# A change to a kernel

A Trainium2 kernel in Tile for eight cores. Each change is traced through the code before it is run; then its result is given, and at the end why.

## The inputs

From the reference program:

~~~python
D_MODEL = 2048
BATCH = 1
SEQ = 256
DEPTH = 1
RET_HEADS = 8
RET_DK = 128
RET_DV = 256
RET_CHUNK = 128
ROPE_BASE = 10000.0
SWA_Q_HEADS = 16
SWA_KV_HEADS = 4
SWA_HEAD_DIM = 64
SWA_WINDOW = 128
SWA_BLOCK = 128
D_FF = 5632
CONV_WIDTH = 3
RMS_EPS = 1e-6
RET_QK_W = RET_HEADS * RET_DK
RET_V_W = RET_HEADS * RET_DV
SWA_Q_W = SWA_Q_HEADS * SWA_HEAD_DIM
SWA_KV_W = SWA_KV_HEADS * SWA_HEAD_DIM
IN_WIDTHS = (RET_QK_W, RET_QK_W, RET_V_W, RET_V_W, SWA_Q_W, SWA_KV_W, SWA_KV_W, D_MODEL, D_MODEL)
IN_WIDTH = sum(IN_WIDTHS)
IN_SPLITS = tuple(int(s) for s in np.cumsum(IN_WIDTHS)[:-1])
kernel_name = "hybrid_retention_swa_sink_convffn"
_drawn_inputs = setup_float32
def setup_float32(seed: int = 0) -> dict:
    key = jax.random.key(0)
    ks = jax.random.split(key, 16)
    f = jnp.float32
    L = DEPTH
    def nrm(k, shape, scale):
        return jax.random.normal(k, shape, f) * scale
    return {
        "x": jax.random.normal(ks[0], (BATCH, SEQ, D_MODEL), f),
        "g_pre_mix": 1.0 + nrm(ks[1], (L, D_MODEL), 0.02),
        "w_in": nrm(ks[2], (L, D_MODEL, IN_WIDTH), D_MODEL ** -0.5),
        "w_ret_o": nrm(ks[3], (L, RET_V_W, D_MODEL), RET_V_W ** -0.5),
        "w_swa_o": nrm(ks[4], (L, SWA_Q_W, D_MODEL), SWA_Q_W ** -0.5),
        "w_out": nrm(ks[5], (L, D_MODEL, D_MODEL), D_MODEL ** -0.5),
        "swa_sinks": nrm(ks[6], (L, SWA_Q_HEADS), 0.5),
        "g_post_mix": 1.0 + nrm(ks[7], (L, D_MODEL), 0.02),
        "g_pre_ffn": 1.0 + nrm(ks[8], (L, D_MODEL), 0.02),
        "w_up": nrm(ks[9], (L, D_MODEL, 2 * D_FF), D_MODEL ** -0.5),
        "conv_w": nrm(ks[10], (L, CONV_WIDTH, 2 * D_FF), CONV_WIDTH ** -0.5),
        "conv_b": nrm(ks[11], (L, 2 * D_FF), 0.01),
        "w_down": nrm(ks[12], (L, D_FF, D_MODEL), D_FF ** -0.5),
        "g_post_ffn": 1.0 + nrm(ks[13], (L, D_MODEL), 0.02),
    }
def setup_float32(seed=0):
    import zlib
    import numpy as np
    out = dict(_drawn_inputs(seed))
    spreads = {}
    factors = {'swa_sinks': 5.094,
     'g_post_mix': 3.433,
     'g_pre_ffn': 3.452,
     'conv_b': 6.883,
     'g_post_ffn': 4.806}
    for name, (base, spread) in spreads.items():
        noise = np.random.default_rng([zlib.crc32(name.encode()), seed]).standard_normal(out[name].shape)
        drawn = base * np.exp(spread * noise) if base else spread * noise
        out[name] = __import__('jax').numpy.asarray(drawn.astype(out[name].dtype))
    for name, factor in factors.items():
        out[name] = (out[name] * factor).astype(out[name].dtype)
    return out
def setup_inputs():
    return {k: jnp.asarray(v).astype(jnp.bfloat16) for k, v in setup_float32(0).items()}
~~~

## The kernel

This version passes the check below.

~~~python
import ml_dtypes
import numpy as np
import concourse.bass as bass
from concourse import mybir
from concourse.replica_groups import get_hbm_peer
BF = mybir.dt.bfloat16
F32 = mybir.dt.float32
ACT = mybir.ActivationFunctionType
OP = mybir.AluOpType
AX = mybir.AxisListType
RG = [list(range(8))]
EPS = 1e-6
KT = 16
WAXES = ("core_a", "core_b", "hbm")
def input_shard_spec():
    return {
        "w_ret_o": (None, None, WAXES),
        "w_swa_o": (None, None, WAXES),
        "w_out": (None, WAXES, None),
        "w_down": (None, WAXES, None),
    }
def _tables():
    d = 128
    inv = 1.0 / (10000.0 ** (np.arange(0, d, 2, dtype=np.float64) / d))
    n = np.arange(16, dtype=np.float64)[None, :]
    a, b = 16 * inv[:, None] * n, inv[:, None] * n
    trig = np.concatenate(
        [np.concatenate([np.cos(a), f * np.sin(a), np.cos(b), f * np.sin(b)], axis=1) for f in (1.0, -1.0)], axis=0)
    lg = np.log(1.0 - 2.0 ** (-5.0 - np.arange(8, dtype=np.float64)))[None, :]
    return trig.astype(np.float32), lg.astype(np.float32)
def kernel(tc, ins, outs):
    with (
        tc.sbuf_pool(name="wp", bufs=1) as wp,
        tc.sbuf_pool(name="sb", bufs=1) as sb,
        tc.sbuf_pool(name="tp", bufs=3) as tp,
        tc.psum_pool(name="ps", bufs=4) as pm,
        tc.psum_pool(name="pb", bufs=4) as pb,
    ):
        with tc.manual_schedule():
            _body(tc, ins, outs, wp, sb, tp, pm, pb)
def _body(tc, ins, outs, wp, sb, tp, pm, pb):
    nc = tc.nc
    x = ins["x"][0]
    w_in, w_up = ins["w_in"][0], ins["w_up"][0]
    w_ret_o, w_swa_o, w_out, w_down = (ins[n][0] for n in ("w_ret_o", "w_swa_o", "w_out", "w_down"))
    out = outs[0][0]
    V, S, T, G = nc.vector, nc.scalar, nc.tensor, nc.gpsimd
    trig_n, lg_n = _tables()
    d_trig = nc.inline_tensor(trig_n, name="c_trig")
    d_lg = nc.inline_tensor(lg_n, name="c_lg")
    def mm_ps(shape, dtype=F32):
        return pm.tile(shape, dtype, name="mm", tag="mm")
    def sbt(name, shape, dtype=BF, tag=None):
        return sb.tile(shape, dtype, name=name, tag=tag or name)
    def f256(name, shape=(128, 256)):
        return tp.tile(list(shape), F32, name=name, tag="f256", bufs=9)
    def b256(name):
        return tp.tile([128, 256], BF, name=name, tag="b256", bufs=5)
    xs = [sbt(f"x{h}", [128, 2048], tag=f"row{h}") for h in range(2)]
    grow = sbt("grow", [16, 128])
    msk = sbt("msk", [128, 2, 128])
    trig = sbt("trig", [128, 2, 256], F32)
    trt = sbt("trt", [128, 4, 16], F32)
    g3 = sbt("g3", [8, 3, 256])
    idb = sbt("idb", [128, 128])
    sel = sbt("sel", [8, 16, 8])
    blk = sbt("blk", [128, 16, 8], F32)
    idf = sbt("idf", [128, 128], F32)
    ones = sbt("ones", [128, 128], F32)
    nhalf = sbt("nhalf", [128, 1], F32)
    lnb = sbt("lnb", [128, 1], F32)
    sqT, skT = sbt("sqT", [128, 256]), sbt("skT", [128, 2, 256])
    nc.sync.dma_start(out=xs[0][:], in_=x[0:128, :])
    nc.scalar.dma_start(out=grow[:], in_=ins["g_pre_mix"][0].rearrange("(k p) -> k p", p=128))
    nc.scalar.dma_start(out=trt[:], in_=d_trig[:, :].rearrange("p (t n) -> p t n", t=4))
    def keep(t, pattern, base, cm, op, fill=0.0):
        G.affine_select(out=t, in_=t, pattern=pattern, compare_op=op, fill=fill, base=base, channel_multiplier=cm)
    V.memset(idb[:], 1.0)
    keep(idb[:], [[-1, 128]], 0, 1, OP.is_equal)
    V.memset(nhalf[:], -0.5)
    V.memset(msk[:], 0.0)
    V.memset(sel[:], 1.0)
    V.memset(blk[:], 1.0 / 2048)
    V.memset(lnb[:], float(np.log(128.0 ** -0.5)))
    V.memset(skT[:], 0.0)
    V.memset(ones[:], 1.0)
    e1 = [sbt(f"e1_{h}", [128, 8, 384]) for h in range(2)]
    r1 = [sbt(f"r1_{h}", [128, 8, 256]) for h in range(2)]
    h2 = [sbt(f"h2_{h}", [128, 8, 256]) for h in range(2)]
    r2 = [t[:, :, 0:256] for t in e1]
    yo = r1
    pidg = nc.gpsimd.partition_id()
    dec = sbt("dec", [128, 256], F32)
    snk = sbt("snk", [128, 2])
    lg = sbt("lg", [128, 1], F32)
    pid = nc.sync.partition_id()
    odd, odd_v, odd_s = pid % 2, nc.vector.partition_id() % 2, nc.scalar.partition_id() % 2
    odd_t = nc.tensor.partition_id() % 2
    chain = []
    def sync_after(d, a):
        tc.add_manual_dep(d.ins, a.ins.name,
                          mybir.DependencyInfo(mybir.DependencyClass.Sync, mybir.DependencyReason.DATA),
                          reason="transfer order")
    def ld(out, in_, depth=2, after=()):
        d = nc.sync.dma_start(out=out, in_=in_)
        deps = [chain[-depth]] if depth and len(chain) >= depth else []
        for a in (*deps, *after):
            sync_after(d, a)
        chain.append(d)
        return d
    def half_off(s, odd, unit):
        return odd * unit if s == 0 else unit - odd * unit
    def cols(base, width, idx, s):
        return w_in[bass.ds(half_off(s, odd, 1024), 1024), bass.ds(idx * width + base, width)].rearrange(
            "(k p) c -> p k c", p=128)
    wa0 = wp.tile([128, 8, 1024], BF, name="wa0", tag="wa0")
    wa1 = wp.tile([128, KT, 512], BF, name="wa1", tag="wa1")
    wa2 = wp.tile([128, KT, 512], BF, name="wa2", tag="wa2")
    wa3 = wp.tile([128, KT, 256], BF, name="wa3", tag="wa3")
    w_ro = wp.tile([128, 16, 256], BF, name="w_ro")
    w_so = wp.tile([128, 8, 256], BF, name="w_so")
    w_o = wp.tile([128, 2, 2048], BF, name="w_o")
    kvh = pid // 2
    w_sq, w_kv, w_k, w_q = wa0[:, :, 0:256], wa0[:, :, 256:384], wa0[:, :, 384:640], wa0[:, :, 640:896]
    w_vs, w_g, w_gr, w_gs = wa1[:, :, 0:256], wa2[:, :, 0:256], wa2[:, :, 256:512], wa3[:]
    for s in range(2):
        nc.sync.dma_start(out=xs[1][:, s * 1024:(s + 1) * 1024], in_=x[128:256, bass.ds(half_off(s, odd, 1024), 1024)])
        if s == 0:
            ld(w_sq, cols(6144, 256, kvh, 0), 0)
            ld(wa0[:, :, 256:320], cols(7168, 64, kvh, 0), 0)
            ld(wa0[:, :, 320:384], cols(7424, 64, kvh, 0), 0)
    ld(w_k, cols(1024, 256, kvh, 0), 0)
    ld(w_q, cols(0, 256, kvh, 0), 4)
    for base, w in ((2048, w_vs), (4096, w_g), (7680, w_gr), (9728, w_gs)):
        for s in range(2):
            ld(w[:, s * 8:s * 8 + 8, :], cols(base, 256, pid, s), 2 if base < 6144 else 3)
    sd = nc.sync.dma_start
    crow = sbt("crow", [44, 128])
    consts, crows = [], []
    gb = sbt("gb", [128, 3, 256])
    gpost, gpre, gpost2 = (gb[:, i, :] for i in range(3))
    for i, n in enumerate(("g_post_mix", "g_pre_ffn", "g_post_ffn")):
        sd(out=g3[:, i, :], in_=ins[n][0].rearrange("(g c) -> g c", c=256))
    xr = [sbt(f"xr{h}", [128, 256]) for h in range(2)]
    for h in range(2):
        consts.append(lambda h=h: sd(out=xr[h][:], in_=x[bass.ds(pid * 16 + h * 128, 16), :].rearrange(
            "a (g c) -> a g c", g=8)))
    for src, nj, o in ((ins["conv_w"][0], 3, 0), (ins["conv_b"], 1, 33)):
        for s in range(2):
            r0 = o + s * 5 * nj
            crows.append(lambda src=src, nj=nj, s=s, r0=r0: nc.gpsimd.dma_start(
                out=crow[r0:r0 + 5 * nj, :],
                in_=src[:, bass.ds(pidg * 704 + 5632 * s, 640)].rearrange("j (b p) -> j b p", p=128)))
            r1_ = o + 10 * nj
            crows.append(lambda src=src, nj=nj, s=s, r0=r1_: nc.gpsimd.dma_start(
                out=crow[r0:r0 + nj, s * 64:s * 64 + 64], in_=src[:, bass.ds(pidg * 704 + 5632 * s + 640, 64)]))
    def some_consts(n):
        for _ in range(min(n, len(consts))):
            consts.pop(0)()
    for k0 in (0, 8):
        ld(w_ro[:, k0:k0 + 8, :], w_ret_o[k0 * 128:(k0 + 8) * 128, :].rearrange("(k p) c -> p k c", p=128), 3)
    def out_loads(after):
        ld(w_so[:], w_swa_o.rearrange("(k p) c -> p k c", p=128), 3, after)
        for kb in range(2):
            ld(w_o[:, kb, :], w_out[kb * 128:(kb + 1) * 128, :], 3)
    w_u, w_d = [None] * 3, [None] * 3
    def ffn_loads():
        for i in range(3):
            c0 = (0, 256, 448)[i]
            t = w_u[i] = wp.tile([128, KT, 512], BF, name=f"w_u{i}", tag=f"wa{(0, 2, 1)[i]}")
            nk = 4 if i == 1 else 8
            for k0 in range(0, KT, nk):
                for s in range(2):
                    yield lambda **kw: ld(
                        t[:, k0:k0 + nk, s * 256:s * 256 + 256],
                        w_up[k0 * 128:(k0 + nk) * 128, bass.ds(pid * 704 + (5632 * s + c0), 256)].rearrange(
                            "(k p) c -> p k c", p=128), **{"depth": 16 // nk, **kw})
        for i in range(3):
            t = w_d[i] = wp.tile([128, 2, 2048], BF, name=f"w_d{i}", tag="wa3" if i == 2 else f"w_d{i}")
            for j in range(2):
                kp = 64 if i == 2 and j == 1 else 128
                r0 = (2 * i + j) * 128
                yield lambda **kw: ld(t[0:kp, j, :], w_down[r0:r0 + kp, :], **kw)
    ffn_ld = ffn_loads()
    def load_more(n, after=(), **kw):
        for i in range(n):
            f = next(ffn_ld, None)
            if f is not None:
                f(after=after if i == 0 else (), **kw)
    hT = [sbt(f"hT{h}", [128, KT, 128]) for h in range(2)]
    rbc = sbt("rbc", [128, 256], F32)
    trg = sbt("trg", [128, 2, 256], F32)
    gcol = sbt("gcol", [128, 16], F32)
    rstd, rstdh, rstd8, ssx = (sbt(n, [128, 2], F32) for n in ("rstd", "rstdh", "rstd8", "ss_"))
    ssx = sbt("ssx", [128, 3], F32)
    snkf = sbt("snkf", [128, 2], F32)
    snd = [sbt(f"snd{h}", [128, 384]) for h in range(2)]
    s0, s1 = sbt("s0", [128, 256]), sbt("s1", [128, 128])
    vv = [sbt(f"vv{h}", [128, 256]) for h in range(2)]
    sv = [sbt(f"sv{h}", [128, 2, 64]) for h in range(2)]
    thg = [sbt(f"thg{n}", [128, 2, 2, 128], F32) for n in range(2)]
    def exch(cc, i, dst, src, **kw):
        inc = cc.remote_dma_broadcast_einops(dst, src, remote_sem=cc.sems[i], **kw)
        cc.wait_inc(cc.sems[i], inc, acquire=[dst])
    def allgather(cc, i, dst, src):
        exch(cc, i, dst[:], src[:], repeat="R p f -> S p R f")
    def scatter(cc, sems, dst, src, h):
        exch(cc, sems[h], dst[:, :, h * 128:(h + 1) * 128],
             src[:, h * 1024:(h + 1) * 1024].rearrange("p (g c) -> p g c", g=8), rearrange="R (S a) g c -> S (a g) R c")
    def half_cols(w, nb):
        h, q = nb // 2, nb % 2
        return w.rearrange("p (g h c) -> p h g c", h=2, c=128)[:, h, 4 * q:4 * q + 4, :]
    def tail_cols(w, nb):
        if nb < 2:
            return half_cols(w, nb)
        return w.rearrange("p (g h c) -> p h g c", h=2, c=128)[:, 1, :, (nb - 2) * 64:(nb - 1) * 64]
    fillers = []
    def fill(n):
        while n > 0 and fillers:
            try:
                n -= next(fillers[0])
            except StopIteration:
                fillers.pop(0)
    def drain(g):
        for _ in g:
            pass
        if g in fillers:
            fillers.remove(g)
    prcv = sbt("prcv", [128, 4, 256])
    def half_proj(p, w, h):
        for b in range(w.shape[2] // 128):
            for k in range(8):
                T.matmul(p[:, b, h * 128:(h + 1) * 128], w[:, k, b * 128:(b + 1) * 128], hT[h][:, k, :],
                         start=(k == 0), stop=(k == 7))
    def pair_ps():
        return pb.tile([128, 2, 256], F32, name="hp", tag="big")
    def to_peer(psnd, p, i):
        S.copy(psnd[:, i:i + 1, :], p[:, bass.ds(1 - odd_s, 1), :])
    def own_sum(p, i, t=None):
        t = f256("ps") if t is None else t
        V.tensor_tensor(t[:].unsqueeze(1), p[:, bass.ds(odd_v, 1), :], prcv[:, i:i + 1, :], OP.add)
        return t
    def pair_send(cc, psnd, i, lo, hi):
        for arm in tc.SwitchCoreId([mybir.EngineType.Pool], n=128):
            peer = get_hbm_peer(arm.pa)
            cc.remote_dma(prcv[:, lo:hi, :], psnd[:, lo:hi, :], remote_sem=cc.sems[i], pid=peer.peer_pid,
                          routing_id=peer.peer_routing_id, dma_engine_mask=peer.peer_dma_mask)
        cc.wait_inc(cc.sems[i], 16, acquire=[prcv[:, lo:hi, :]])
    def gates(n, s):
        w = (w_gr, w_gs)[s]
        p = pb.tile([128, 2, 128], F32, name="gp", tag="big")
        for b in range(2):
            for k in range(KT):
                T.matmul(p[:, b, :], w[:, k, b * 128:(b + 1) * 128], hT[n][:, k, :],
                         start=(k == 0), stop=(k == KT - 1))
                if (b, k) != (1, KT - 1):
                    yield 1
        gt = f256("gt", (128, 2, 128))
        V.tensor_tensor(gt[:], p[:], rbc[:, n * 128:(n + 1) * 128].unsqueeze(1).to_broadcast([128, 2, 128]), OP.mult)
        S.activation(thg[n][:, s], gt[:], ACT.Tanh, scale=0.5)
        yield 1
    def rope(p, name):
        a, b = f256("rope_a"), f256("rope_b")
        G.tensor_tensor(a[:], p[:], trg[:, 0, :], OP.mult)
        V.tensor_tensor(b[0:64, :], p[64:128, :], trg[64:128, 1, :], OP.mult)
        V.tensor_tensor(b[64:128, :], p[0:64, :], trg[0:64, 1, :], OP.mult)
        q = sbt(name, [128, 256])
        V.tensor_tensor(q[:], a[:], b[:], OP.add)
        return q
    sw = {}
    def swa_scores(n):
        nk = 128 * (n + 1)
        p = mm_ps([128, 2, 256])
        for j in range(2):
            T.matmul(p[:, j, 0:nk], sqT[:, n * 128:(n + 1) * 128], skT[:, j, 0:nk], start=True, stop=True)
        mk = msk[:].rearrange("p a n -> p (a n)")[:, 256 - nk:256].unsqueeze(1).to_broadcast([128, 2, nk])
        sc = tp.tile([128, 2, 256], F32, name="sc", tag="sm", bufs=4)
        V.scalar_tensor_tensor(sc[:, :, 0:nk], p[:, :, 0:nk], rstd8[:, n:n + 1], mk, OP.mult, OP.add)
        sw[n] = dict(nk=nk, sc=sc)
    def swa_max(n):
        s = sw[n]
        nk, sc = s["nk"], s["sc"]
        m, d, nm = (tp.tile([128, 2], F32, name=i) for i in ("m", "d", "nm"))
        V.tensor_reduce(m[:], sc[:, :, 0:nk], AX.X, OP.max)
        V.tensor_tensor(m[:], m[:], snkf[:], OP.max)
        V.tensor_scalar(nm[:], m[:], -1.0, None, OP.mult)
        V.tensor_tensor(d[:], snkf[:], m[:], OP.subtract)
        e = tp.tile([128, 2, 256], F32, name="e", tag="sm", bufs=4)
        sm, es = (tp.tile([128, 2], F32, name=i) for i in ("smx", "es"))
        for j in range(2):
            S.activation(e[:, j, 0:nk], sc[:, j, 0:nk], ACT.Exp, bias=nm[:, j:j + 1], accum_out=sm[:, j:j + 1])
        S.activation(es[:], d[:], ACT.Exp)
        s.update(e=e, sm=sm, es=es)
    def swa_norm(n):
        s = sw[n]
        nk, e, sm, es = s["nk"], s["e"], s["sm"], s["es"]
        V.tensor_tensor(sm[:], sm[:], es[:], OP.add)
        V.reciprocal(sm[:], sm[:])
        pp = tp.tile([128, 2, 256], BF, name="pp", tag="smb", bufs=4)
        for j in range(2):
            V.tensor_scalar(pp[:, j, 0:nk], e[:, j, 0:nk], sm[:, j:j + 1], None, OP.mult)
        s["pp"] = pp
    def swa_trans(n):
        pp = sw[n]["pp"]
        pt = mm_ps([128, 2, 2, 128], BF)
        for j in range(2):
            for c in range(n + 1):
                T.transpose(pt[:, j, c, :], pp[:, j, c * 128:(c + 1) * 128], idb[:])
        pT = tp.tile([128, 2, 2, 128], BF, name="pT", tag="smb", bufs=4)
        S.copy(pT[:, :, 0:n + 1, :], pt[:, :, 0:n + 1, :])
        sw[n]["pT"] = pT
    def swa_out(n):
        pT = sw[n]["pT"]
        po = mm_ps([128, 2, 128])
        for j in range(2):
            for c in range(n + 1):
                T.matmul(po[:, j, :], sv[c][:].rearrange("p a c -> p (a c)"), pT[:, j, c, :],
                         start=(c == 0), stop=(c == n))
        S.copy(snd[n][0:64, 256:384], po[0:64, 0, :])
        S.copy(snd[n][64:128, 256:384], po[64:128, 1, :])
    rt_ = {}
    def ret_gate(n):
        p = mm_ps([128, 256])
        for k in range(KT):
            T.matmul(p[:], hT[n][:, k, :], w_g[:, k, :], start=(k == 0), stop=(k == KT - 1))
        th, g2 = f256("th"), f256("g2")
        S.activation(th[:], p[:], ACT.Tanh, scale=rstdh[:, n:n + 1])
        V.scalar_tensor_tensor(g2[:], th[:], 1.0, p[:], OP.add, OP.mult)
        rt_.setdefault(n, {}).update(g2=g2)
    def ret_out(n):
        po = mm_ps([128, 256])
        if n == 0:
            T.matmul(po[:], s0[:, 0:128], vv[0][:], start=True, stop=True)
        else:
            T.matmul(po[:], s0[:, 128:256], vv[0][:], start=True, stop=False)
            T.matmul(po[:], s1[:], vv[1][:], start=False, stop=True)
        ss = tp.tile([128, 1], F32, name="ss")
        jk = b256("jk")
        S.activation(jk[:], po[:], ACT.Square, accum_out=ss[:])
        V.tensor_scalar(ss[:], ss[:], 1.0 / 256, EPS, OP.mult, OP.add)
        G.tensor_tensor(ss[:], ss[:], nhalf[:], OP.pow)
        rt_.setdefault(n, {}).update(po=po, ss=ss)
    def ret_scale(n):
        r = rt_[n]
        ss = r["ss"]
        V.tensor_tensor(ss[:], ss[:], rstdh[:, n:n + 1], OP.mult)
        rt = b256("rt")
        V.scalar_tensor_tensor(rt[:], r["po"][:], ss[:], r["g2"][:], OP.mult, OP.mult)
        r["rt"] = rt
    def ret_trans(n):
        rt = rt_[n]["rt"]
        pt = mm_ps([128, 2, 128], BF)
        for c in range(2):
            T.transpose(pt[:, c, :], rt[:, c * 128:(c + 1) * 128], idb[:])
        marks[f"snd{n}"] = V.tensor_copy(snd[n][:, 0:256], pt[:].rearrange("p a c -> p (a c)"))
    mxs, marks = {}, {}
    def mix_in(n):
        pr = mm_ps([128, 2, 128])
        for b in range(2):
            for k in range(16):
                T.matmul(pr[:, b, :], w_ro[:, k, b * 128:(b + 1) * 128],
                         e1[n][:, k // 2, (k % 2) * 128:(k % 2 + 1) * 128], start=(k == 0), stop=(k == 15))
                if (b, k) != (1, 15):
                    yield 1
        m1 = f256("m1", (128, 2, 128))
        V.scalar_tensor_tensor(m1[:], thg[n][:, 0], 1.0, pr[:], OP.add, OP.mult)
        yield 1
        mxs[n] = mx = tp.tile([128, 2, 128], BF, name="mx", tag="b256", bufs=5)
        m2 = f256("m2", (128, 2, 128))
        for b in range(2):
            psw = mm_ps([128, 128])
            for k in range(8):
                T.matmul(psw[:], w_so[:, k, b * 128:(b + 1) * 128],
                         e1[n][:, k, 256:384], start=(k == 0), stop=(k == 7))
                if k < 7:
                    yield 1
            V.scalar_tensor_tensor(m2[:, b], thg[n][:, 1, b], 1.0, psw[:], OP.add, OP.mult)
            V.tensor_tensor(mx[:, b], m1[:, b], m2[:, b], OP.add)
            yield 1
    def mix_out(cc, n):
        mx = mxs[n]
        part = sbt(f"part{n}", [128, 2048], tag=f"row{n}")
        jobs = [(nb, i) for nb in range(4) for i in range(2)]
        pws = {}
        def mm(j, kb):
            nb, i = j
            if j not in pws:
                pws[j] = pb.tile([128, 2, 128], F32, name="big", tag="big")
            T.matmul(pws[j][:], mx[:, kb, :], half_cols(w_o[:, kb, :], nb)[:, i * 2:i * 2 + 2, :],
                     start=(kb == 0), stop=(kb == 1))
        for j in jobs[:3]:
            mm(j, 0)
        for j in jobs:
            nb, i = j
            if j not in pws:
                mm(j, 0)
            mm(j, 1)
            o = part[:, (nb * 4 + i * 2) * 128:(nb * 4 + i * 2 + 2) * 128].rearrange("p (g c) -> p g c", c=128)
            if i == 0:
                V.tensor_scalar(o, pws[j][:], 0.5, None, OP.mult)
            else:
                marks[f"ev{n}{nb}"] = S.activation(o, pws[j][:], ACT.Copy, scale=0.5)
            if nb % 2 and i:
                scatter(cc, (2 + 2 * n, 3 + 2 * n), r1[n], part, nb // 2)
            yield
    blkm = blk[:].rearrange("p a g -> p (a g)")
    def rowsum(src):
        py = mm_ps([128, 256])
        for r in range(8):
            T.matmul(py[:], idb[:], src[:, r, :], start=(r == 0), stop=(r == 7))
        return py
    def rowstat(src, on_dve=False):
        jk = b256("jk2")
        ss = tp.tile([128, 1], F32, name="ss2")
        rs = tp.tile([128, 1], F32, name="rs2")
        if on_dve:
            V.scalar_tensor_tensor(jk[:], src, 1.0, src, OP.mult, OP.mult, accum_out=ss[:])
        else:
            S.activation(jk[:], src, ACT.Square, accum_out=ss[:])
        yield rs
        pss = mm_ps([128, 1])
        T.matmul(pss[:], blkm, ss[:], start=True, stop=True)
        V.tensor_scalar(rs[:], pss[:], EPS, None, OP.add)
        G.tensor_tensor(rs[:], rs[:], nhalf[:], OP.pow)
        yield rs
    x2 = [sbt(f"x2_{n}", [128, 256], F32) for n in range(2)]
    def norm1(cc, n):
        py = rowsum(r1[n])
        st = rowstat(py[:])
        next(st)
        t = f256("t1")
        V.tensor_tensor(t[:], py[:], gpost, OP.mult)
        yield
        rs = next(st)
        yield
        V.scalar_tensor_tensor(x2[n][:], t[:], rs[:], xr[n][:], OP.mult, OP.add)
        st = rowstat(x2[n][:], True)
        next(st)
        yield
        rs = next(st)
        yield
        hh = b256("hh")
        V.scalar_tensor_tensor(hh[:], x2[n][:], rs[:], gpre, OP.mult, OP.mult)
        yield
        pt = mm_ps([128, 2, 128], BF)
        for c in range(2):
            T.transpose(pt[:, c, :], hh[:, c * 128:(c + 1) * 128], idb[:])
        s2 = sbt(f"s2_{n}", [128, 256])
        marks[f"ag{n}"] = (V.tensor_copy if n else S.copy)(
            s2[:].rearrange("p (b g a) -> p b g a", b=2, g=8), pt[:].rearrange("p b (a g) -> p b g a", g=8))
        allgather(cc, 6 + n, h2[n], s2)
        yield
    ust = sbt("us", [128, 11, 258], tag="us")
    us = [ust[:, b, :] for b in range(11)]
    aT = [sbt(f"aT{h}", [128, 6, 128]) for h in range(2)]
    cc_ = sbt("ccol", [128, 44], F32)
    warm = sbt("warm", [128, 1], F32)
    eps = sbt("eps", [128, 1], F32)
    G.memset(eps[:], EPS)
    def ccol(j, b):
        if b < 10:
            c = (j * 5 if j < 3 else 33) + b % 5 + (b // 5) * (15 if j < 3 else 5)
        else:
            c = 30 + j if j < 3 else 43
        return cc_[:, c:c + 1]
    cvs, pend, hold = {}, [], [False]
    def later(f):
        pend.append(f)
        if not hold[0]:
            let_go()
    def let_go(n=99):
        for _ in range(min(n, len(pend))):
            pend.pop(0)()
    def up_block(n, b):
        if b < 10:
            c = b % 5
            t = w_u[c // 2]
            o = (64 if c == 4 else (c % 2) * 128) + (b // 5) * 256
        else:
            t, o = w_u[2], 192
        p = pb.tile([128, 128], F32, name="up", tag="big")
        for k in range(KT):
            g, cb_ = k // 2, k % 2
            T.matmul(p[:], t[:, k, o:o + 128], h2[n][:, :, cb_ * 128 + g * 16:cb_ * 128 + g * 16 + 16],
                     start=(k == 0), stop=(k == KT - 1))
            if k == 7:
                yield
        o = n * 128
        S.copy(us[b][:, o + 2:o + 130], p[:])
        c0, c1, c2 = (tp.tile([128, 128], F32, name=i, tag="f128", bufs=16) for i in ("c0", "c1", "c2"))
        S.activation(c0[:], p[:], ACT.Identity, scale=ccol(2, b), bias=ccol(3, b))
        cvs[n, b] = c2
        def conv():
            V.scalar_tensor_tensor(c1[:], us[b][:, o + 1:o + 129], ccol(1, b), c0[:], OP.mult, OP.add)
            V.scalar_tensor_tensor(c2[:], us[b][:, o:o + 128], ccol(0, b), c1[:], OP.mult, OP.add)
        later(conv)
    def up_gen(n, b):
        m = 128 if b < 5 else 64
        if b < 5:
            yield from up_block(n, b + 5)
            yield
            yield from up_block(n, b)
            cg, cv = cvs[n, b + 5][:], cvs[n, b][:]
        else:
            yield from up_block(n, 10)
            cm = cvs[n, 10]
            cv, cg = cm[0:64, :], cm[64:128, :]
        ge = tp.tile([128, 128], F32, name="ge", tag="f128", bufs=16)
        def glu():
            S.activation(ge[0:m, :], cg, ACT.Gelu_apprx_tanh)
            V.tensor_tensor(aT[n][0:m, b, :], ge[0:m, :], cv, OP.mult)
        later(glu)
        yield
    def up_pairs(n, *bs):
        for b in bs:
            yield from up_gen(n, b)
    def run(g, n=99):
        for _ in range(n):
            try:
                next(g)
            except StopIteration:
                return
    pds = {}
    def ffn_down(n, nbs, late_kb=6):
        if n not in pds:
            pds[n] = sbt(f"pard{n}", [128, 2048], tag=f"row{n}")
        parts = 2 if (n, nbs) == (1, (3,)) else 1
        ng = 4 // parts
        jobs = [(nb, i) for nb in nbs for i in range(parts)]
        pws = {}
        def mm(j, kb):
            if j not in pws:
                pws[j] = pb.tile([128, ng * 128], F32, name="big", tag="big")
            w = w_d[kb // 2][:, kb % 2, :]
            w = tail_cols(w, j[0]) if n else w[:, j[0] * 512:(j[0] + 1) * 512].rearrange("p (g c) -> p g c", c=128)
            g, c = w.shape[1] // parts, w.shape[2]
            T.matmul(pws[j][:].rearrange("p (g c) -> p g c", c=c), aT[n][:, kb, :], w[:, j[1] * g:(j[1] + 1) * g, :],
                     start=(kb == 0), stop=(kb == 5))
        if late_kb < 6:
            for j in jobs:
                for kb in range(late_kb):
                    mm(j, kb)
            yield
        if n == 0:
            for j in jobs[:2]:
                for kb in range(late_kb, 5):
                    mm(j, kb)
        for i, j in enumerate(jobs):
            for kb in range(5 if n == 0 and i < 2 else late_kb % 6, 6):
                mm(j, kb)
            evict_down(n, j, pws[j], ng)
    def evict_down(n, j, pw, ng):
        nb, i = j
        o = pds[n][:, nb * 512 + i * ng * 128:nb * 512 + (i + 1) * ng * 128]
        marks["down"] = (S.copy if nb % 2 == 0 or i else V.tensor_copy)(o, pw[:])
    late = []
    def norm2(c2_, n):
        ss = tp.tile([128, 3], F32, name="ssh")
        rs = tp.tile([128, 1], F32, name="rs2")
        t = f256("t1")
        jk = b256("jk2")
        cuts = [0, 128, 192, 256] if n else [0, 128, 256]
        last = len(cuts) - 2
        def add_up(h):
            T.matmul(pss[:], blkm, ss[:, h:h + 1], start=(h == 0), stop=(h == last))
        for h, c in enumerate(slice(*c) for c in zip(cuts, cuts[1:])):
            if n == 0:
                py = ysum[:, c]
            else:
                py = mm_ps([128, c.stop - c.start])
                for r in range(8):
                    T.matmul(py[:], idb[:], r2[n][:, r, c], start=(r == 0), stop=(r == 7))
                py = py[:]
            S.activation(jk[:, c], py, ACT.Square, accum_out=ss[:, h:h + 1])
            V.tensor_tensor(t[:, c], py, gpost2[:, c], OP.mult)
            if h == 0:
                pss = mm_ps([128, 1])
            if 0 < h < last:
                add_up(h - 1)
            yield
        add_up(last - 1)
        add_up(last)
        o = sbt(f"o_{n}", [128, 256])
        if n == 0:
            V.tensor_scalar(rs[:], pss[:], EPS, None, OP.add)
            G.tensor_tensor(rs[:], rs[:], nhalf[:], OP.pow)
            yield
            V.scalar_tensor_tensor(o[:], t[:], rs[:], x2[n][:], OP.mult, OP.add)
        else:
            S.activation(rs[:], pss[:], ACT.Sqrt, bias=eps[:])
            V.reciprocal(rs[:], rs[:])
            V.scalar_tensor_tensor(o[:], t[:], rs[:], x2[n][:], OP.mult, OP.add)
        og = out[n * 128:(n + 1) * 128, :].rearrange("(r a) (g c) -> (a g) r c", a=16, g=8)
        step = 128 if n == 0 else 32
        for i in range(128 // step):
            ps = slice(i * step, (i + 1) * step)
            exch(c2_, 4 + n + i, yo[n][ps], o[ps], repeat="R p f -> S p R f")
            if n:
                (nc.scalar if i % 2 == 0 else nc.sync).dma_start(out=og[ps], in_=yo[n][ps])
            else:
                late.append(lambda: sync_after(sd(out=og[ps], in_=yo[n][ps]), marks["down"]))
        yield
    with tc.collective(replica_groups=RG, sems=10, shared_outs=[t[:] for t in (*e1, *r1, *h2, prcv)]) as cc:
        nc.gpsimd.dma_start(out=lg[:], in_=d_lg[0, bass.ds(pidg, 1)].partition_broadcast(128))
        nc.gpsimd.dma_start(out=snk[:], in_=ins["swa_sinks"][0, bass.ds(pidg * 2, 2)].partition_broadcast(128))
        V.tensor_copy(idf[:], idb[:])
        G.iota(dec[:], [[1, 256]], base=0, channel_multiplier=-1, allow_small_or_imprecise_dtypes=True)
        keep(msk[:, 0, :], [[1, 128]], 0, -1, OP.is_gt, -1e30)
        keep(msk[:, 1, :], [[-1, 128]], 0, 1, OP.is_ge, -1e30)
        def outer(i, j):
            return [trt[:, a, :].unsqueeze(2 if a < 2 else 1).to_broadcast([128, 16, 16]) for a in (i, j)]
        warm_ps = mm_ps([128, 128])
        for i in range(20):
            T.matmul(warm_ps[:], idb[:], idb[:], start=True, stop=True)
        for t, pairs, op in ((0, ((0, 2), (1, 3)), OP.subtract), (1, ((1, 2), (0, 3)), OP.add)):
            u = [f256("tg", (128, 16, 16)) for _ in pairs]
            for v, p in zip(u, pairs):
                G.tensor_tensor(v[:], *outer(*p), OP.mult)
            G.tensor_tensor(trig[:, t, :].rearrange("p (i j) -> p i j", i=16), u[0][:], u[1][:], op)
        junk = sbt("junk", [128, 2048], tag="us")
        def stat(h):
            V.tensor_scalar(rstd[:, h:h + 1], ssx[:, h:h + 1], 1.0 / 2048, EPS, OP.mult, OP.add)
            G.tensor_tensor(rstd[:, h:h + 1], rstd[:, h:h + 1], nhalf[:], OP.pow)
        S.activation(junk[:], xs[0][:], ACT.Square, accum_out=ssx[:, 0:1])
        S.activation(junk[:, 0:1024], xs[1][:, 0:1024], ACT.Square, accum_out=ssx[:, 1:2])
        S.activation(dec[:], dec[:], ACT.Exp, scale=lg[:], bias=lnb[:])
        S.activation(junk[:, 1024:2048], xs[1][:, 1024:2048], ACT.Square, accum_out=ssx[:, 2:3])
        keep(dec[:], [[1, 256]], 0, -1, OP.is_ge)
        pg = mm_ps([128, 16], BF)
        T.transpose(pg[:], grow[:], idb[0:16, 0:16])
        V.tensor_copy(gcol[:], pg[:])
        def x_trans(h, s):
            pt = mm_ps([128, 8, 128], BF)
            for j in range(8):
                c = s * 1024 + j * 128
                T.transpose(pt[:, j, :], xs[1][:, c:c + 128] if h else
                            xs[0][:, bass.ds(half_off(s, odd_t, 1024) + j * 128, 128)], idb[:])
            V.tensor_tensor(hT[h][:, s * 8:s * 8 + 8, :], pt[:],
                            gcol[:, bass.ds(half_off(s, odd_v, 8), 8)].unsqueeze(2).to_broadcast([128, 8, 128]), OP.mult)
        x_trans(0, 0)
        x_trans(1, 0)
        x_trans(0, 1)
        stat(0)
        keep(blk[:], [[-8, 16], [0, 8]], 0, 1, OP.is_ge)
        keep(blk[:], [[8, 16], [0, 8]], 7, -1, OP.is_ge)
        keep(sel[:], [[0, 16], [1, 8]], 0, -1, OP.is_equal)
        psnd = sbt("psnd", [128, 4, 256], tag="us")
        psq, pk, pq = pair_ps(), pair_ps(), pair_ps()
        pkv = mm_ps([128, 1, 256])
        half_proj(psq, w_sq, 0)
        half_proj(psq, w_sq, 1)
        half_proj(pkv, w_kv, 0)
        half_proj(pkv, w_kv, 1)
        x_trans(1, 1)
        V.tensor_tensor(ssx[:, 1:2], ssx[:, 1:2], ssx[:, 2:3], OP.add)
        stat(1)
        half_proj(pk, w_k, 0)
        to_peer(psnd, psq, 0)
        S.copy(psnd[:, 1:2, :], pkv[:])
        pair_send(cc, psnd, 8, 0, 2)
        for f in crows[:4]:
            f()
        half_proj(pk, w_k, 1)
        to_peer(psnd, pk, 2)
        half_proj(pq, w_q, 0)
        for h in range(2):
            dg = tp.tile([128, 128], F32, name="dg", tag="f128", bufs=16)
            V.tensor_scalar(dg[:], idf[:], rstd[:, h:h + 1], None, OP.mult)
            pr_ = mm_ps([128, 128])
            T.matmul(pr_[:], ones[:], dg[:], start=True, stop=True)
            S.copy(rbc[:, h * 128:(h + 1) * 128], pr_[:])
        V.tensor_scalar(rstdh[:], rstd[:], 0.5, None, OP.mult)
        V.tensor_scalar(rstd8[:], rstd[:], 0.125, None, OP.mult)
        V.tensor_tensor(trg[:], trig[:], rbc[:].unsqueeze(1).to_broadcast([128, 2, 256]), OP.mult)
        V.tensor_copy(snkf[:], snk[:])
        half_proj(pq, w_q, 1)
        to_peer(psnd, pq, 3)
        pair_send(cc, psnd, 9, 2, 4)
        own_sum(psq, 0, sqT)
        kvs = b256("kvs")
        V.tensor_tensor(kvs[:].unsqueeze(1), pkv[:], prcv[:, 1:2, :], OP.add)
        G.tensor_tensor(skT[64:128, 1, :], kvs[0:64, :], rbc[0:64, :], OP.mult)
        for f in crows[4:]:
            f()
        V.tensor_tensor(skT[0:64, 0, :], kvs[0:64, :], rbc[0:64, :], OP.mult)
        def vs_gen(h):
            p = mm_ps([128, 256])
            for k in range(KT):
                T.matmul(p[:], hT[h][:, k, :], w_vs[:, k, :], start=(k == 0), stop=(k == KT - 1))
                if k == 7:
                    yield
            S.activation(vv[h][:], p[:], ACT.Copy, scale=rstd[:, h:h + 1])
            yield
        vs0, vs1 = vs_gen(0), vs_gen(1)
        fillers += [gates(0, 0), gates(0, 1), gates(1, 0), gates(1, 1)]
        run(vs0)
        swa_scores(0)
        swa_max(0)
        run(vs1)
        kT = rope(own_sum(pk, 2), "kT")
        qT = rope(own_sum(pq, 3), "qT")
        swa_norm(0)
        ret_gate(0)
        fill(12)
        p = mm_ps([128, 256])
        T.matmul(p[:], kT[:, 0:128], qT[:], start=True, stop=True)
        V.tensor_tensor(s0[:], p[:], dec[:], OP.mult)
        p = mm_ps([128, 128])
        T.matmul(p[:], kT[:, 128:256], qT[:, 128:256], start=True, stop=True)
        V.tensor_tensor(s1[:], p[:], dec[:, 0:128], OP.mult)
        fill(16)
        swa_trans(0)
        ret_out(0)
        for h in range(2):
            p = mm_ps([128, 64], BF)
            T.transpose(p[:], kvs[64:128, h * 128:(h + 1) * 128], idb[64:128, 64:128])
            V.tensor_scalar(sv[h][:], p[:].unsqueeze(1).to_broadcast([128, 2, 64]), rstd[:, h:h + 1], None, OP.mult)
        fill(8)
        swa_out(0)
        ret_scale(0)
        swa_scores(1)
        fill(20)
        ret_trans(0)
        allgather(cc, 0, e1[0], snd[0])
        out_loads([marks["snd0"]])
        some_consts(2)
        swa_max(1)
        ret_gate(1)
        swa_norm(1)
        fill(28)
        ret_out(1)
        swa_trans(1)
        ret_scale(1)
        load_more(1)
        m0 = mix_in(0)
        run(m0, 16)
        swa_out(1)
        run(m0, 16)
        ret_trans(1)
        allgather(cc, 1, e1[1], snd[1])
        run(m0)
        pgb = pb.tile([128, 2, 256], F32, name="gb2", tag="big")
        T.matmul(pgb[:], sel[:].rearrange("p a g -> p (a g)"), g3[:, 0:2, :], start=True, stop=True)
        S.copy(gb[:, 0:2, :], pgb[:])
        fill(16)
        fillers.append(mix_in(1))
        mo = mix_out(cc, 0)
        run(mo)
        load_more(6, [marks["ev03"]])
        n1, mo = norm1(cc, 0), mix_out(cc, 1)
        fill(24)
        run(n1, 1)
        fill(10)
        run(n1, 1)
        S.activation(warm[:], nhalf[:], ACT.Gelu_apprx_tanh)
        run(n1, 1)
        fill(28)
        run(n1, 2)
        fill(20)
        run(n1)
        load_more(2, [marks["ag0"]])
        fill(200)
        pc = mm_ps([128, 44], BF)
        T.transpose(pc[:], crow[:], idb[0:44, 0:44])
        V.tensor_copy(cc_[:], pc[:])
        pgb = mm_ps([128, 256])
        T.matmul(pgb[:], sel[:].rearrange("p a g -> p (a g)"), g3[:, 2, :], start=True, stop=True)
        S.copy(gpost2, pgb[:])
        run(mo)
        load_more(7, [marks["ev13"]])
        V.memset(ust[:, :, 0:2], 0.0)
        for t in aT:
            G.memset(t[64:128, 5, :], 0.0)
        n1 = norm1(cc, 1)
        u = up_pairs(0, 0, 1, 2, 3)
        run(u, 6)
        hold[0] = True
        run(n1, 1)
        run(u, 1)
        run(n1, 2)
        run(u, 2)
        let_go(1)
        run(u, 2)
        run(n1, 2)
        run(u, 2)
        let_go(1)
        run(u, 1)
        run(n1)
        load_more(99, [marks["ag1"]], depth=4)
        G.tensor_copy(w_u[2][:, :, 256:320], w_u[2][:, :, 448:512])
        G.memset(w_d[2][64:128, 1, :], 0.0)
        some_consts(99)
        let_go()
        hold[0] = False
        run(u)
        run(up_pairs(0, 4, 5))
        run(up_pairs(1, 0, 1))
        run(ffn_down(0, (0, 1, 2, 3), 3))
    ysum = sbt("ysum", [128, 256])
    with tc.collective(replica_groups=RG, sems=10, shared_ins=[pds[0][:]],
                       shared_outs=[t[:] for t in (*e1, *r1, ysum)]) as cc:
        inc = cc.remote_dma_broadcast_einops(ysum[:], pds[0][:], remote_sem=cc.sems[0], local_sem=cc.sems[1],
                                             reduce="R (S a) (g c) -> S (a g) c", op=OP.add, sizes=dict(g=8))
        cc.wait_inc(cc.sems[1], nc.gpsimd.remote_dma_broadcast_local_sem_inc, acquire=[ysum[:]],
                    block_collective=True)
        cc.wait_inc(cc.sems[0], inc, acquire_for_writing=[pds[0][:]])
        u = up_pairs(1, 2, 3, 4, 5)
        run(u, 11)
        n2 = norm2(cc, 0)
        run(n2, 2)
        run(u, 2)
        run(n2, 1)
        run(u, 2)
        run(n2)
        run(u)
        run(ffn_down(1, (0, 1), 4))
        S.activation(warm[:], eps[:], ACT.Sqrt)
        scatter(cc, (2, 3), r2[1], pds[1], 0)
        for q in range(2):
            run(ffn_down(1, (2 + q,)))
            exch(cc, (3, 9)[q], r2[1][:, :, 128 + q * 64:192 + q * 64],
                 pds[1][:, 1024 + q * 512:1536 + q * 512].rearrange("p (g c) -> p g c", g=8),
                 rearrange="R (S a) g c -> S (a g) R c")
        late.pop()()
        run(norm2(cc, 1))
~~~

## The check

Each version is built for the chip and then run in the instruction-level simulator with its race detector on. The run must end, and the outputs must be finite and agree with the reference within bounds. A version can fail by a data race, a semaphore race, a deadlock, NaN or inf, wrong values, a read of memory that it has not written, or a refusal by the build. The simulator fills memory that was never written with NaN and refuses most reads of bytes that still belong to an earlier tile. Tile gives a tile its slot at its first write; tiles of one tag take their slots in the order in which the code first writes them, while other ready work may be reordered; a deadlock over slots is found when the kernel is built. The race detector takes semaphore waits and drains, with what follows from them, as order. Queue order serves between TensorE's matmuls and transposes, except in the row-tile case below; on another engine it does not order a compute instruction's write after an earlier compute instruction's read, whatever the distance. It also counts as data races, when nothing orders them, two engines on one PSUM bank and 32-partition quadrant, reads included; two matmuls from different row tiles of one tiling mode into one bank and quadrant; and two Pool instructions in which different Q7 cores both read or both write the same 16 partitions, the cores being counted from each operand's start partition. A wait on an engine's compute instruction covers its earlier compute instructions. Most reads of SBUF or PSUM bytes last written under another tensor's name are refused, padding included.

## Change 1, to the kernel above

~~~diff
--- before.py
+++ after.py
@@ -113,16 +113,16 @@
     def cols(base, width, idx, s):
         return w_in[bass.ds(half_off(s, odd, 1024), 1024), bass.ds(idx * width + base, width)].rearrange(
             "(k p) c -> p k c", p=128)
-    wa0 = wp.tile([128, 8, 1024], BF, name="wa0", tag="wa0")
-    wa1 = wp.tile([128, KT, 512], BF, name="wa1", tag="wa1")
-    wa2 = wp.tile([128, KT, 512], BF, name="wa2", tag="wa2")
-    wa3 = wp.tile([128, KT, 256], BF, name="wa3", tag="wa3")
+    wx = wp.tile([128, 12288], BF, name="wx", tag="wx")
+    wy = wp.tile([128, 12288], BF, name="wy", tag="wy")
+    wa0 = wx[:, 0:8192].rearrange("p (k c) -> p k c", k=8)
     w_ro = wp.tile([128, 16, 256], BF, name="w_ro")
     w_so = wp.tile([128, 8, 256], BF, name="w_so")
     w_o = wp.tile([128, 2, 2048], BF, name="w_o")
     kvh = pid // 2
     w_sq, w_kv, w_k, w_q = wa0[:, :, 0:256], wa0[:, :, 256:384], wa0[:, :, 384:640], wa0[:, :, 640:896]
-    w_vs, w_g, w_gr, w_gs = wa1[:, :, 0:256], wa2[:, :, 0:256], wa2[:, :, 256:512], wa3[:]
+    w_vs, w_g, w_gr, w_gs = (t.rearrange("p (k c) -> p k c", k=16) for t in (
+        wx[:, 8192:12288], wy[:, 0:4096], wy[:, 4096:8192], wy[:, 8192:12288]))
     for s in range(2):
         nc.sync.dma_start(out=xs[1][:, s * 1024:(s + 1) * 1024], in_=x[128:256, bass.ds(half_off(s, odd, 1024), 1024)])
         if s == 0:
@@ -163,20 +163,20 @@
         ld(w_so[:], w_swa_o.rearrange("(k p) c -> p k c", p=128), 3, after)
         for kb in range(2):
             ld(w_o[:, kb, :], w_out[kb * 128:(kb + 1) * 128, :], 3)
-    w_u, w_d = [None] * 3, [None] * 3
+    w_u, w_d = [None] * 2, [None] * 3
     def ffn_loads():
+        for i in range(2):
+            c0, n = (0, 384)[i], (384, 320)[i]
+            t = wp.tile([128, 12288], BF, name=f"w_u{i}", tag=("wx", "wy")[i])
+            w_u[i] = t = t[:, 0:32 * n].rearrange("p (k s c) -> p k s c", s=2, c=n)
+            for s in (1, 0):
+                for k0 in range(0, KT, 4):
+                    yield lambda **kw: ld(
+                        t[:, k0:k0 + 4, s, :],
+                        w_up[k0 * 128:(k0 + 4) * 128, bass.ds(pid * 704 + (5632 * s + c0), n)].rearrange(
+                            "(k p) c -> p k c", p=128), **{"depth": 3, **kw})
         for i in range(3):
-            c0 = (0, 256, 448)[i]
-            t = w_u[i] = wp.tile([128, KT, 512], BF, name=f"w_u{i}", tag=f"wa{(0, 2, 1)[i]}")
-            nk = 4 if i == 1 else 8
-            for k0 in range(0, KT, nk):
-                for s in range(2):
-                    yield lambda **kw: ld(
-                        t[:, k0:k0 + nk, s * 256:s * 256 + 256],
-                        w_up[k0 * 128:(k0 + nk) * 128, bass.ds(pid * 704 + (5632 * s + c0), 256)].rearrange(
-                            "(k p) c -> p k c", p=128), **{"depth": 16 // nk, **kw})
-        for i in range(3):
-            t = w_d[i] = wp.tile([128, 2, 2048], BF, name=f"w_d{i}", tag="wa3" if i == 2 else f"w_d{i}")
+            t = w_d[i] = wp.tile([128, 2, 2048], BF, name=f"w_d{i}", tag=f"w_d{i}")
             for j in range(2):
                 kp = 64 if i == 2 and j == 1 else 128
                 r0 = (2 * i + j) * 128
@@ -474,14 +474,13 @@
     def up_block(n, b):
         if b < 10:
             c = b % 5
-            t = w_u[c // 2]
-            o = (64 if c == 4 else (c % 2) * 128) + (b // 5) * 256
+            w = w_u[c // 3][:, :, b // 5, c % 3 * 128:c % 3 * 128 + 128]
         else:
-            t, o = w_u[2], 192
+            w = w_u[1][:, :, :, 256:320]
         p = pb.tile([128, 128], F32, name="up", tag="big")
         for k in range(KT):
             g, cb_ = k // 2, k % 2
-            T.matmul(p[:], t[:, k, o:o + 128], h2[n][:, :, cb_ * 128 + g * 16:cb_ * 128 + g * 16 + 16],
+            T.matmul(p[:], w[:, k], h2[n][:, :, cb_ * 128 + g * 16:cb_ * 128 + g * 16 + 16],
                      start=(k == 0), stop=(k == KT - 1))
             if k == 7:
                 yield
@@ -494,26 +493,25 @@
             V.scalar_tensor_tensor(c1[:], us[b][:, o + 1:o + 129], ccol(1, b), c0[:], OP.mult, OP.add)
             V.scalar_tensor_tensor(c2[:], us[b][:, o:o + 128], ccol(0, b), c1[:], OP.mult, OP.add)
         later(conv)
-    def up_gen(n, b):
+    def glu(n, b):
         m = 128 if b < 5 else 64
         if b < 5:
-            yield from up_block(n, b + 5)
-            yield
-            yield from up_block(n, b)
             cg, cv = cvs[n, b + 5][:], cvs[n, b][:]
         else:
-            yield from up_block(n, 10)
-            cm = cvs[n, 10]
-            cv, cg = cm[0:64, :], cm[64:128, :]
+            cv, cg = cvs[n, 10][0:64, :], cvs[n, 10][64:128, :]
         ge = tp.tile([128, 128], F32, name="ge", tag="f128", bufs=16)
-        def glu():
+        def f():
             S.activation(ge[0:m, :], cg, ACT.Gelu_apprx_tanh)
             V.tensor_tensor(aT[n][0:m, b, :], ge[0:m, :], cv, OP.mult)
-        later(glu)
-        yield
-    def up_pairs(n, *bs):
+        later(f)
+    def up(n, *bs):
         for b in bs:
-            yield from up_gen(n, b)
+            g = b if isinstance(b, tuple) else (b,)
+            for c in (*(b + 5 for b in g if b < 5), *(10 if b == 5 else b for b in g)):
+                yield from up_block(n, c)
+                if c < 5 or c == 10:
+                    glu(n, min(c, 5))
+                yield
     def run(g, n=99):
         for _ in range(n):
             try:
@@ -731,7 +729,7 @@
         ret_out(1)
         swa_trans(1)
         ret_scale(1)
-        load_more(1)
+        load_more(2)
         m0 = mix_in(0)
         run(m0, 16)
         swa_out(1)
@@ -758,7 +756,7 @@
         run(n1, 2)
         fill(20)
         run(n1)
-        load_more(2, [marks["ag0"]])
+        load_more(1, [marks["ag0"]])
         fill(200)
         pc = mm_ps([128, 44], BF)
         T.transpose(pc[:], crow[:], idb[0:44, 0:44])
@@ -772,7 +770,7 @@
         for t in aT:
             G.memset(t[64:128, 5, :], 0.0)
         n1 = norm1(cc, 1)
-        u = up_pairs(0, 0, 1, 2, 3)
+        u = up(0, 0, 1, 2, (3, 4), 5)
         run(u, 6)
         hold[0] = True
         run(n1, 1)
@@ -787,14 +785,12 @@
         run(u, 1)
         run(n1)
         load_more(99, [marks["ag1"]], depth=4)
-        G.tensor_copy(w_u[2][:, :, 256:320], w_u[2][:, :, 448:512])
         G.memset(w_d[2][64:128, 1, :], 0.0)
         some_consts(99)
         let_go()
         hold[0] = False
         run(u)
-        run(up_pairs(0, 4, 5))
-        run(up_pairs(1, 0, 1))
+        run(up(1, 0, 1))
         run(ffn_down(0, (0, 1, 2, 3), 3))
     ysum = sbt("ysum", [128, 256])
     with tc.collective(replica_groups=RG, sems=10, shared_ins=[pds[0][:]],
@@ -804,7 +800,7 @@
         cc.wait_inc(cc.sems[1], nc.gpsimd.remote_dma_broadcast_local_sem_inc, acquire=[ysum[:]],
                     block_collective=True)
         cc.wait_inc(cc.sems[0], inc, acquire_for_writing=[pds[0][:]])
-        u = up_pairs(1, 2, 3, 4, 5)
+        u = up(1, 2, 3, 4, 5)
         run(u, 11)
         n2 = norm2(cc, 0)
         run(n2, 2)
~~~

### Trace

1. The hunks in order.
 - Tiles `wa0..wa3` become `wx`, `wy` ([128, 12288] bf16). `wa0` is a view of `wx[:, 0:8192]`.
 - `w_vs` is a view of the rest of `wx`. `w_g, w_gr, w_gs` are views of `wy`.
 - `ffn_loads` makes two `w_u` tiles (tags `wx`, `wy`) of 384 and 320 columns per half. `w_d[2]` gets its own tag.
 - `up_block` picks its weight view `w`. For block 10 that is a [128, 2, 64] stationary operand.
 - `up_gen`/`up_pairs` become `glu`/`up`, which accept tuples.
 - The `load_more` counts go from 1, 6, 2, 7 to 2, 6, 1, 7.
 - The Pool copy `G.tensor_copy(w_u[2]...)` goes. `u` covers all of row block 0.

2. Space. Before: wa0 is 8·1024·2 = 16384 bytes, wa1 and wa2 16384 each, wa3 8192, `w_d0` and `w_d1` 8192 each, together 73728. After: 2·24576 + 3·8192 = 73728. The total does not move.

3. Views of the first tiles. `wx[:, 0:8192]` with k=8 gives c=1024, so `wa0[:, :, 640:896]` has the same shape as before. `wx[:, 8192:12288]` with k=16 gives [128, 16, 256] for `w_vs`. `wy` splits into three such 4096-element pieces. The loads write `w[:, s*8:s*8+8, :]` for s=0,1, which covers all 16 k before `vs_gen`, `ret_gate` and `gates` read. Columns 896 to 1023 of `wa0` are unwritten and no line reads them.

4. Shapes of the new loads. i=0: n=384, 32·384 = 12288, the whole tile. i=1: n=320, 10240 elements; the last 2048 of the slot are neither written nor read under `w_u1`. Destination `t[:, k0:k0+4, s, :]` is [128, 4, n]. Source rows k0·128 to (k0+4)·128 with "(k p) c -> p k c" give [128, 4, n]. Source columns are 704·pid + 5632·s + {0..383, 384..703}: exactly 704 per half. The lambda reads `t, k0, s, c0, n` from the suspended generator, and `load_more` calls `f` straight after `next`, so the values are those of its own trip.

5. Counts. Loads 1 to 8 fill `w_u0`, 9 to 16 `w_u1`, 17 to 22 `w_d`. The calls issue 2, 6 (total 8), 1 (total 9), 7 (total 16), then the rest. All `w_u` loads are therefore issued before `u = up(0, ...)`, and `w_u[1]` exists before block 8 asks for it.

6. Could the slot of `wx` be asked for while readers are still to be written? Its readers are `half_proj` on `w_sq, w_kv, w_k, w_q` and both `vs_gen`. The last is `run(vs1)`, before `load_more(2)`. The sync queue waits on TensorE work that needs only earlier loads. No cycle.

7. Same question for `wy`. Its readers are `ret_gate(0)`, `ret_gate(1)` and four `gates` generators. Each generator yields 31 + 1 = 32 units, 128 in all. The fills before `mix_in(1)` is appended are 12+16+8+20+28+16 = 100. Then `fill(24)` gives 124 and `fill(10)` 134, so the last gate ends during that one. Load 9 comes later, after `fill(28)`, `fill(20)` and `run(n1)`. Loads 3 to 8, issued earlier, go to `wx` only. So the merged tile is released by instructions already in the program. The gates need `rbc` and a "big" bank, neither fed by load 9.

8. Ordering of the overwritten weights. The old views and `w_u` share bytes under different tiles; the new tile's first write waits for release, which depends on all accessors of the old one. Each of the new DMAs then writes a disjoint (k0, s) region, and reads of `w_u` wait on these writes. No unordered pair appears. The added "depth" of 3 only orders transfers after earlier ones.

9. Block addressing. c=0,1,2 take `w_u[0]` at 0, 128, 256. c=3 and 4 take `w_u[1]` at 0 and 128, which are global 384 and 512. `b // 5` selects s: 0 for blocks 0 to 4, 1 for 5 to 9. Block 10 takes 256:320 of both halves, global 640 to 703, matching `crow`'s offset 640. Everything is covered once.

10. Block 10's operand. `w_u[1][:, :, :, 256:320]` is [128, 16, 2, 64]; `w[:, k]` is [128, 2, 64], steps 320 and 1. Flattened, columns 0 to 63 are s=0 (value) and 64 to 127 are s=1 (gate). Output partitions agree with `cv` = `cm[0:64]`, `cg` = `cm[64:128]`. The old code packed these side by side with the removed copy; does one need it? The Trainium skill's SBUF page describes an operand as a start address plus step/count pairs, partitions from dim 0 only, and dims 1 and 2 here stay within a row. It is bf16 with 128 columns, not above the array. The builder's shape check on a stationary operand of two free dims is not printed; other lines flatten `sel` and `sv` first, so some doubt remains. The Trainium skill's TensorE page limits fast weight load by column step but says nothing of a two-level pattern.

11. The removed copy. It read 448:512 and wrote 256:320 of old `w_u[2]`. No remaining line names `w_u[2]`. Nothing else depended on its wait.

12. Steps of `up`. Each block yields at k==7 and once at its end, so a pair gives 4, as before; block 10 gives 2. The first-part runs total 6+1+2+2+2+1 = 14: pairs 0, 1, 2 (12) and block 8. That sequence, its held convs and the two `let_go(1)` equal the old ones. The final `run(u)` then does 9, 3, glu 3, 4, glu 4, 10, glu 5.

13. Does (3, 4) break `f128`'s 16 slots or a dict entry? From `c2` of block 8 to its read by glu 3 come 3 (block 9) + 3 (block 3) + `ge` = 7 tiles. From block 9's `c2` to glu 4: 3 + 1 + 3 + 1 = 8. Both are under 16, and `hold` is False. `cvs[0, 8]`, `[0, 9]` are set before glu 3 and 4 look them up. In `glu`, `cv, cg, ge, m` are locals of each call, and the pended conv precedes its glu.

14. `min(c, 5)` maps 10 to 5, so `aT[n][0:64, 5, :]` is written; partitions 64 to 127 stay zero by `G.memset`. `up(1, 0, 1)` and `up(1, 2, 3, 4, 5)` give the old orders, and `run(u, 11)` stops at the same point. All of `aT[0]` is written before `ffn_down(0, ...)`.

15. `w_d[2]` in its own slot: rows 0:64 of j=1 come from the load, 64:128 from the memset; disjoint, both before `ffn_down`.

16. Weighing: no fault found. The riskiest new access is the [128, 2, 64] stationary view, closed for hardware by in-row steps and for values by the s order; its acceptance by the builder is the remaining doubt. The second risk, the release of `wy`, closes with 134 ≥ 128 before load 9. The forecast is a pass.

Verdict before the run: it passes the check (chance of passing: 82 in 100).

### Result

The version was refused by the build.

~~~text
AssertionError: matmul: the stationary operand (lhsT) lowers to [[12288, 128], [320, 2], [1, 64]], which must be a [K, M] pattern with exactly one free dimension (got 3 dims including the partition dim); slice or rearrange lhsT so its free dims merge (the compiler back end: "RHS AP can only have one free dimension")
~~~

## Trying a fix

The message refuses a stationary operand [[12288, 128], [320, 2], [1, 64]]: 128 partitions one tile row apart, then two free dims. Change 1 brings it in with `w = w_u[1][:, :, :, 256:320]`; `w[:, k]` for block 10 takes 64 columns of each half. The halves lie n = 320 apart, so a step of 320 over a run of 64 cannot merge. Step 10 checked the flattened order and left this shape rule as a doubt. Blocks 0 to 9 fix the half by `b // 5` and keep one run of 128. A repair must give every matmul one free dim while value goes to partitions 0 to 63 and gate to 64 to 127. Two 64-column matmul groups into those partitions do this without the removed Pool copy, extra loads or another weight layout.

~~~diff
--- before.py
+++ after.py
@@ -475,14 +475,16 @@
         if b < 10:
             c = b % 5
-            w = w_u[c // 3][:, :, b // 5, c % 3 * 128:c % 3 * 128 + 128]
+            ws = [w_u[c // 3][:, :, b // 5, c % 3 * 128:c % 3 * 128 + 128]]
         else:
-            w = w_u[1][:, :, :, 256:320]
+            ws = [w_u[1][:, :, s, 256:320] for s in range(2)]
         p = pb.tile([128, 128], F32, name="up", tag="big")
-        for k in range(KT):
-            g, cb_ = k // 2, k % 2
-            T.matmul(p[:], w[:, k], h2[n][:, :, cb_ * 128 + g * 16:cb_ * 128 + g * 16 + 16],
-                     start=(k == 0), stop=(k == KT - 1))
-            if k == 7:
-                yield
+        for s, w in enumerate(ws):
+            for k in range(KT):
+                g, cb_ = k // 2, k % 2
+                T.matmul(p[s * 64:s * 64 + w.shape[2], :], w[:, k],
+                         h2[n][:, :, cb_ * 128 + g * 16:cb_ * 128 + g * 16 + 16],
+                         start=(k == 0), stop=(k == KT - 1))
+                if s == 0 and k == 7:
+                    yield
         o = n * 128
         S.copy(us[b][:, o + 2:o + 130], p[:])
~~~

Every `w[:, k]` now has one free dim, of 128 or 64 columns. Block 10's groups run one after the other into different quadrants, so neither start flag touches the other's sums. Both use all 128 rows, hence no second row tile. Each block still yields once inside, so the `run` counts hold, and space is unchanged. The new risk is the 64-column output starting at partition 64, a placement no earlier matmul here uses; a fault hidden by the refusal is also possible. Chance of passing: 84 in 100.

The patched version passed the check.

The pass confirms that the builder takes the two 64-column groups and that both halves come out right; the patched version was not run on a chip. The patch cures the fault and adds no wait. It gives up the single full-width product: block 10 now takes 32 matmuls per row block, not 16. A packed copy in the 2048 unused elements per partition under `w_u1` (16 · 128) would be another place to mend.

## Why change 1 failed

The builder's message supplies the rule: the free dims of `lhsT` have to merge into one, which needs the outer step to equal the inner step times its count, here 64, not 320. Before the change, `t[:, k, o:o + 128]` with `o` = 192 was one run that held both halves, because the Pool copy had put the 64 gate columns right behind the 64 value columns. The change removed the copy and left the halves apart in `w_u[1]`.

On a chip. The build refuses this version, so no program exists and nothing reaches a chip.

The trace in hindsight. Step 10 reached the place and wrote down the steps 320 and 1, but left the builder's rule open. It leaned on the SBUF page's general operand form; a pattern that fits that form may still be refused as `lhsT`. Step 16 called the view "closed for hardware by in-row steps"; in-row steps answer only the partition rule, so its "no fault found" and its forecast of a pass were wrong.

Step 10 asked whether the packing copy was needed. Step 11 checked only the remaining names and waits, not why the copy existed. That copy, and the flattening of `sel` and `sv` that step 10 noticed, were printed evidence for a single free dim.

The patched version shows a way without the copy: each half alone is one run, and its output partitions put value before gate. The counts in steps 2 and 7 hold: 73728 bytes both ways, and 134 units filled against 128 gate units.

To carry over. When a change hands a matmul a sliced multi-dim view as lhsT, for instance after it removes a packing copy, write out its steps and counts and check that the free dims merge into one; the builder here accepts only one.
